# A change to a kernel

A Trainium2 kernel in Tile. Each change is traced through the code before it is run; then its result is given, and at the end why.

## The inputs

From the reference program:

~~~python
D_MODEL = 1024
BATCH = 1
SEQ = 512
DEPTH = 1
ROPE_THETA = 500000.0
POS_OFFSET_MAX = 4096
MLA_HEADS = 8
MLA_NOPE = 64
MLA_ROPE = 32
MLA_V = 64
Q_LORA = 256
KV_LORA = 128
ATTN_QBLOCK = 128
MOBA_HEADS = 8
MOBA_HD = 64
MOBA_ROT = MOBA_HD // 4
MOBA_BLOCK = 256
MOBA_TOPK = 3
MOBA_QCHUNK = 128
MIX_WIDTH = MLA_HEADS * MLA_V + MOBA_HEADS * MOBA_HD
IN_COLS = Q_LORA + KV_LORA + MLA_ROPE + 3 * MOBA_HEADS * MOBA_HD
N_EXPERTS = 32
MOE_TOPK = 4
D_FF = 1024
SWIGLU_LIMIT = 7.0
SWIGLU_ALPHA = 1.702
MOE_BLOCK = 128
DN_ALPHA = (2.0 * DEPTH) ** 0.25
DN_BETA = (8.0 * DEPTH) ** -0.25
kernel_name = 'hymba_mla_moba_gptoss_deepnorm'
~~~

The reference program's inputs, by name, type and shape:

~~~text
x: float32 [1, 512, 1024]
positions: int32 [1, 512]
w_in: float32 [1, 1024, 1952]
q_a_norm: float32 [1, 256]
w_q_b: float32 [1, 256, 768]
kv_a_norm: float32 [1, 128]
w_kv_b: float32 [1, 128, 1024]
w_o: float32 [1, 1024, 1024]
ln1_g: float32 [1, 1024]
ln1_b: float32 [1, 1024]
w_router: float32 [1, 1024, 32]
b_router: float32 [1, 32]
w_gate: float32 [1, 32, 1024, 1024]
b_gate: float32 [1, 32, 1024]
w_up: float32 [1, 32, 1024, 1024]
b_up: float32 [1, 32, 1024]
w_down: float32 [1, 32, 1024, 1024]
b_down: float32 [1, 32, 1024]
ln2_g: float32 [1, 1024]
ln2_b: float32 [1, 1024]
~~~

## The kernel

This version passes the check below. Parts that the changes do not touch are left out, as marked.

~~~python
import math
from contextlib import ExitStack
import numpy as np
import concourse.bass as bass
import concourse.tile as tile
from concourse import mybir
from concourse._compat import with_exitstack
F32 = mybir.dt.float32
F32R = mybir.dt.float32r
BF16 = mybir.dt.bfloat16
I32 = mybir.dt.int32
AF = mybir.ActivationFunctionType
ALU = mybir.AluOpType
AX = mybir.AxisListType
PSUM = bass.MemoryType.PSUM
DRAM = bass.MemoryType.DRAM
P = 128
T = 512
NT = T // P
D = 1024
KD = D // P
E = 32
FF = 1024
DN_ALPHA = 2.0 ** 0.25
NLARGE = 16
NFIX = 1
NEG = -1.0e30
NBMAX = 64
RANK_OF_STEP = [0, 1]
# ... lines 30 to 32 left out
LARGE = [r < NLARGE for r in RANK_OF_STEP]
_C = {}
def _const_array():
    cols = []
    def put(name, a):
        a = np.asarray(a, np.float32)
        off = sum(c.shape[1] for c in cols)
        _C[name] = (off, a.shape[1])
        cols.append(a)
    p = np.arange(P)
    put("ident", np.eye(P))
    put("iota", np.tile(np.arange(T)[None, :], (P, 1)))
    ia = (500000.0 ** (-np.arange(0, 32, 2) / 32.0)).astype(np.float32)
    ib = (500000.0 ** (-np.arange(0, 16, 2) / 16.0)).astype(np.float32)
    put("invrow", np.tile(np.concatenate([ia, ib])[None, :], (P, 1)))
# ... lines 48 to 55 left out
    put("keyrow", np.tile(key[None, :], (P, 1)))
# ... lines 57 to 64 left out
    put("seqrow", np.tile(seq[None, :], (P, 1)))
    put("iodup", np.tile(np.concatenate([np.arange(64)] * 2 + [np.arange(64, 96)] * 4)[None, :], (P, 1)))
    put("j64", np.tile((64.0 * np.arange(8))[None, :], (P, 1)))
    return np.ascontiguousarray(np.concatenate(cols, 1))
CONST = _const_array()
def _const_bf16():
    import ml_dtypes
    p = np.arange(P)
    a = np.concatenate([np.eye(P), np.where(p[None, :] <= p[:, None], 0.0, NEG), p[:, None] < p[None, :],
                        np.ones((P, P))], 1)
    return np.ascontiguousarray(a.astype(ml_dtypes.bfloat16))
CONSTB = _const_bf16()
@with_exitstack
def kernel_body(ctx: ExitStack, tc: tile.TileContext, a: dict, out: bass.AP, dbg=None):
    nc = tc.nc
    dbg = dbg or {}
    V, S, G, PE = nc.vector, nc.scalar, nc.gpsimd, nc.tensor
    cp = ctx.enter_context(tc.tile_pool(name="cp", bufs=1))
    ring = ctx.enter_context(tc.tile_pool(name="ring", bufs=8))
    dr = ctx.enter_context(tc.tile_pool(name="dr", bufs=1, space=DRAM))
    def rtile(name, dt=F32):
        return ring.tile([P, 4096], dt, tag="ring", name=name)
    NW = CONST.shape[1]
    x1d = dr.tile([T, D], F32, name="x1d")
    hxh, hxl = rtile("hxh", F32R), rtile("hxl", F32R)
    hq, hk, hwk, hwv, hat, hpt = (rtile(n) for n in ("hq", "hk", "hwk", "hwv", "hat", "hpt"))
    def k8(ap):
        return ap.rearrange("p (k t) -> p k t", k=KD)
# ... lines 93 to 101 left out
    cst = cp.tile([P, NW], F32, name="cst")
    def C(name):
        o, n = _C[name]
        return cst[:, o:o + n]
    post = cp.tile([P, NT], I32, name="post")
    gT = cp.tile([P, 3], F32, name="gT")
    cstb = cp.tile([P, 4, P], BF16, name="cstb")
    identb, cmaskb, ustrb, onesb = (cstb[:, i, :] for i in range(4))
    epst = cp.tile([P, 3], F32, name="epst")
    dumm = epst[:, 2:3]
    tokc = cp.tile([P, NT, 2], BF16, name="tokc")
# ... lines 113 to 127 left out
    ident = C("ident")
    V.memset(epst[:, 0:1], 1e-6)
    V.memset(epst[:, 1:2], 1e-5)
    pp = ctx.enter_context(tc.tile_pool(name="pp", bufs=8, space=PSUM))
    def bank(name):
        return pp.tile([P, 512], F32, tag="b", name=name)
    pE = tc.alloc_tile_pool(name="pE", bufs=1, side="right")
    qkT = pE.tile([P, 8, T], F32, name="qkT")
    vmo = pE.tile([P, NT, 512], F32, name="vmo")
    pB = tc.alloc_tile_pool(name="pB", bufs=1)
    def wsplit(src, n, name):
        h = pB.tile([P, 512], F32R, tag="wh", name="h" + name, bufs=3)
        l = pB.tile([P, 512], F32R, tag="wl", name="l" + name, bufs=3)
        S.copy(h[:, 0:n], src)
        V.tensor_tensor(l[:, 0:n], src, h[:, 0:n].bitcast(F32), ALU.subtract)
        return h, l
    def proj_k(ps, k, h, l, n, ts_=range(NT)):
        for t in ts_:
            o = ps[t][:, 0:n]
            tt = slice(t * P, (t + 1) * P)
            PE.matmul(o, xh[:, k, tt], h[:, 0:n], start=(k == 0), stop=False)
            PE.matmul(o, xh[:, k, tt], l[:, 0:n], start=False, stop=False)
            PE.matmul(o, xl[:, k, tt], h[:, 0:n], start=False, stop=(k == KD - 1))
    INV2PI = 1.0 / (2.0 * math.pi)
    MAGIC = 12582912.0
# ... lines 153 to 155 left out
        for dst, sh, off in ((sn, 0.0, 0.0), (cn, 0.25, math.pi / 2)):
# ... lines 157 to 167 left out
    cs = pB.tile([P, 2, NT, 24], F32, name="cs")
    posf = pB.tile([P, NT], F32, name="posf")
    ang = pB.tile([P, NT, 24], F32, name="ang")
    nb0 = pB.tile([P, NT, 24], F32, name="nb0")
    sins = []
    def trig():
        V.tensor_copy(posf, post)
        V.tensor_tensor(ang, posf.unsqueeze(2).to_broadcast([P, NT, 24]),
                        C("invrow").unsqueeze(1).to_broadcast([P, NT, 24]), ALU.mult)
        yield from sincos(ang, nb0, cs[:, 1], cs[:, 0])
        V.tensor_scalar(angT, posb_i, C("invT"), None, ALU.mult)
        yield from sincos(angT, nbT, sinT, cosT)
    angT = hk[:, 512:1024]
    nbT = hk[:, 1024:1536]
    sinT = pB.tile([P, T], F32, name="sinT")
    cosT = pB.tile([P, T], F32, name="cosT")
# ... lines 184 to 194 left out
    class Proj:
        def __init__(self):
            self.pend = []
            self.spl = {}
            self.left = 3 * KD * 2
            self.steps = self.gen()
        def adv(self, n=1):
            for _ in range(n):
                next(self.steps, None)
        def split(self, g):
            if g >= 3 * KD or g in self.spl:
                return
            if g == 2 * KD:
                assert prep_done[0]
                nc.sync.dma_start(wV, a["wB"][2])
            w = (wQ, wK, wV)[g // KD]
            self.spl[g] = wsplit(w[:, g % KD, :], 512, f"s{g}")
# ... lines 212 to 234 left out
        def evac(self, ci, t, ps):
# ... lines 236 to 238 left out
            tok = pB.tile([P, 512], F32, tag="tok", name=f"tok{ci}_{t}", bufs=4)
            S.activation(tok, ps, AF.Copy, scale=0.125 if ci == 0 else 1.0)
            tv = tok.rearrange("p (h d) -> p h d", h=8)
            u = pB.tile([P, 8, 2, 8], F32, tag="ropu", name=f"ru{ci}_{t}")
            w_ = pB.tile([P, 8, 2, 8], F32, tag="ropw", name=f"rw{ci}_{t}")
# ... lines 244 to 251 left out
            def tr():
                pt = bank(f"ptok{ci}_{t}")
                for j in range(4):
                    PE.transpose(pt[:, j * P:(j + 1) * P], tok[:, j * P:(j + 1) * P], ident)
                V.tensor_copy(qkT[:, ci * 4:ci * 4 + 4, t * P:(t + 1) * P],
                              pt.rearrange("p (j q) -> p j q", j=4))
            self.pend.append(tr)
    pj = Proj()
    lat = pB.tile([P, NT, 416], F32, name="lat")
    latT = pB.tile([P, 3, T], F32, name="latT")
    junk = pB.tile([P, 256], BF16, name="junk")
    ss = pB.tile([P, 2, NT], F32, name="ss")
    kro = pB.tile([P, NT, 4, 32], F32, name="kro")
    krt = pB.tile([P, 4, NT, 16], F32, name="krt")
    SC_A = 1.0 / math.sqrt(96.0)
# ... lines 267 to 270 left out
    for dst in sins:
# ... lines 272 to 334 left out
    class Unit:
        count = 0
        def __init__(self, pr, i, pool):
            self.pr, self.i, self.pool = pr, i, pool
            self.n = (i + 1) * P
            self.un = Unit.count
            Unit.count += 1
            self.tg = f"{pr}_{i}"
        def scores(self):
# ... lines 344 to 357 left out
            nmrs = pool.tile([P, 4], F32, tag="nm", name="nm" + tg, bufs=3)
            self.nm, self.rs = nmrs[:, 0:2], nmrs[:, 2:4]
            self.pb = pb0 if self.un % 2 else pool.tile([P, 2, T], F32, tag="pb", name="pb" + tg)
# ... lines 361 to 365 left out
        def norm(self):
            n = self.n
            V.reciprocal(self.rs, self.rs)
            for s in range(2):
                V.tensor_scalar(self.pb[:, s, :n], self.pb[:, s, :n], self.rs[:, s:s + 1], None, ALU.mult)
        def trans(self):
            n, i = self.n, self.i
            self.PT = PTb[self.un % 2]
            for s in range(2):
                pt = bank(f"pt{self.tg}_{s}")
                for j in range(i + 1):
                    PE.transpose(pt[:, j * P:(j + 1) * P], self.pb[:, s, j * P:(j + 1) * P], ident)
                if s == 0:
                    V.tensor_copy(self.PT[:, s, 0:n], pt[:, 0:n])
                else:
                    S.copy(self.PT[:, s, 0:n], pt[:, 0:n])
        def av(self):
            pr, i = self.pr, self.i
            pv = bank("av" + self.tg)
            v, hh = (vml, pr) if pr < 4 else (vmo, pr - 4)
            for j in range(i + 1):
                for s in range(2):
                    c0 = (2 * hh + s) * 64
                    PE.matmul(pv[64 * s:64 * s + 64, 0:P], v[:, j, c0:c0 + 64],
                              self.PT[:, s, j * P:(j + 1) * P], start=(j == 0), stop=(j == i))
            S.copy(attnT[:, pr, i * P:(i + 1) * P], pv[:, 0:P])
            if pr >= 4:
                moba_av[i] += 1
    pipe = [None, None]
    def run_units(units, fill, flush=False):
        for u in units + ([None, None] if flush else []):
            p1, p2_ = pipe
# ... lines 398 to 421 left out
        last = t == NT - 1
# ... lines 423 to 433 left out
    def mix_to(n):
        while mix_pos[0] < n and mix_step():
            pass
    def bfill(u, w):
        if u.pr >= 4 or u.i == 3:
            pj.adv(100)
            while pj.pend:
                pj.pend.pop(0)()
            if u.pr >= 4 and w:
                mix_to(min(3, u.pr - 3))
        else:
            pj.adv(1)
    run_units([Unit(pr, i, pB) for pr, i in seqB], bfill)
    pB.release()
    accp = ctx.enter_context(tc.tile_pool(name="accp", bufs=1))
    acc = accp.tile([P, NT, D], F32, name="acc")
    RT = accp.tile([P, NT, 5, E], BF16, name="RT")
    PG = accp.tile([P, NT, 2 * E], F32, name="PG")
    TTr = accp.tile([P, T], F32R, name="TT")
    TT = TTr.bitcast(F32)
    psel = accp.tile([96, E], BF16, name="psel")
    ordi = accp.tile([1, E], I32, name="ordi")
    nbi = accp.tile([1, 1], I32, name="nbi")
    cnt = accp.tile([P, E + 1], F32, name="cnt")
    rank = accp.tile([P, 1], F32, name="rank")
    capc = accp.tile([P, 1], F32, name="capc")
    nbc = accp.tile([P, 1], F32, name="nbc")
    b3 = accp.tile([96, 2, FF], BF16, name="b3")
    br = accp.tile([P, E], F32, name="br")
    maskd = accp.tile([P, NT, 4, E], BF16, name="maskd")
    pg = accp.tile([P, NT, 4, E], F32, name="pg")
    p2 = tc.alloc_tile_pool(name="p2", bufs=1)
    lng = p2.tile([P, 2, D], F32, name="lng")
    wr = p2.tile([P, KD, E], F32, name="wr")
# ... lines 468 to 471 left out
    def load_acc(t):
        nc.sync.dma_start(acc[:, t, :], a["x"][t * P:(t + 1) * P, :])
# ... lines 474 to 479 left out
    def wload(src, e, name, nchunk=1):
        sv = src[e].rearrange("o (p k) f -> p (o k f)", p=P)
        ts = []
        for h in range(2):
            w = rtile(f"{name}{h}")
            n = 4096 // nchunk
            for c in range(nchunk):
                nc.sync.dma_start(w[:, n * c:n * c + n], sv[:, 4096 * h + n * c:4096 * h + n * c + n])
            ts.append(w.rearrange("p (k f) -> p k f", k=4))
        return ts
    e0 = bass.ds(0, 1)
    early = [wload(a["w_gate"], e0, "wg0"), wload(a["w_up"], e0, "wu0")]
    def bias_prep(i):
        bs = bst[i]
        S.copy(b3[:, i], bs)
        V.tensor_tensor(bs[32:64], bs[32:64], b3[32:64, i], ALU.subtract)
        V.tensor_tensor(bs[64:96], bs[64:96], b3[64:96, i], ALU.subtract)
        yield
        S.copy(b3[32:64, i], bs[32:64])
        S.copy(b3[64:96, i], bs[64:96])
        yield
        V.tensor_tensor(bs[64:96], bs[64:96], b3[64:96, i], ALU.subtract)
        S.copy(b3[64:96, i], bs[64:96])
        yield
    def layer_norm(z, dst, gb, t, pool):
        st = pool.tile([P, 2, 6], F32, tag="lnst", name=f"lnst{t}", bufs=2)
        mv = pool.tile([P, 2], F32, tag="lnmv", name=f"lnmv{t}", bufs=2)
        nb = pool.tile([P, 1], F32, tag="lnnb", name=f"lnnb{t}", bufs=2)
# ... lines 508 to 521 left out
    iota = C("iota")
    def gen_ln(t):
        while t not in mix_done:
            yield
        z = acc[:, t, :]
        x1 = p2.tile([P, D], F32, tag="x1", name=f"x1_{t}")
# ... lines 528 to 531 left out
        x1T = p2.tile([P, KD, P], F32, tag="x1T", name=f"x1T{t}")
# ... lines 533 to 545 left out
        ls = p2.tile([P, P], F32, tag="ls", name=f"ls{t}")
        V.tensor_copy(ls, pl[:, 0:P])
        S.activation(z, x1, AF.Copy, scale=DN_ALPHA)
# ... lines 549 to 551 left out
        lg = p2.tile([P, E], F32, tag="lg", name=f"lg{t}")
# ... lines 553 to 556 left out
        mx = p2.tile([P, 8], F32, tag="mx8", name=f"mx8{t}")
        mi = p2.tile([P, 8], mybir.dt.uint32, tag="mi8", name=f"mi8{t}")
        tv = p2.tile([P, 4], F32, tag="tv", name=f"tv{t}")
        tsn = p2.tile([P, 2], F32, tag="ts", name=f"ts{t}")
        ts, nv0 = tsn[:, 0:1], tsn[:, 1:2]
        mif = p2.tile([P, 4], F32, tag="mif", name=f"mif{t}")
        eq = p2.tile([P, 4, E], F32, tag="eq", name=f"eq{t}")
# ... lines 564 to 586 left out
    def chain(*gs):
        for g in gs:
            yield from g
    lnq = chain(gen_ln(0), gen_ln(1), gen_ln(2), gen_ln(3))
    bq = chain(bias_prep(0), bias_prep(1))
    def cfill(u, w):
# ... lines 593 to 607 left out
        if u.i == 3 and q >= 4:
            next(lnq, None)
    run_units([Unit(pr, i, p2) for i in range(1, NT) for pr in range(4, 8)], cfill, True)
    S.activation(dumm, epst[:, 0:1], AF.Sqrt)
    if "attnT" in dbg:
        nc.sync.dma_start(dbg["attnT"], attnT)
    mix_to(KD * NT)
    early.append(wload(a["w_down"], e0, "wd0"))
    tk = C("tokid")
    G.tensor_copy(tokc[:, :, 0], tk[:, 0:NT])
    G.tensor_copy(tokc[:, :, 1], tk[:, NT:])
    G.tensor_copy(RT[:, :, 0, :], tk[:, 0:NT].unsqueeze(2).to_broadcast([P, NT, E]))
    G.tensor_copy(RT[:, :, 1, :], tk[:, NT:].unsqueeze(2).to_broadcast([P, NT, E]))
    for _ in lnq:
        pass
    p2.release()
    pE.release()
    p3 = ctx.enter_context(tc.tile_pool(name="p3", bufs=1))
    def ps_gu(name):
        return bank(name)
    def ps_tr(name):
        return bank(name).rearrange("p (a b) -> p a b", a=4)
    def ps_cb(name):
        return [bank(f"{name}c{c}") for c in range(2)]
    bd3 = p3.tile([96, D], F32R, name="bd3")
    Y = [p3.tile([P, 2, 512], F32R, name=f"Y{i}") for i in range(2)]
    Z = [p3.tile([P, 4, 256], F32R, name=f"Z{i}") for i in range(2)]
    ip = p3.tile([P, 2], F32, name="ip")
    iz = p3.tile([P, 4], F32, name="iz")
    Yo = [z_.rearrange("p a b -> p (a b)").rearrange("p (a b) -> p a b", a=2) for z_ in Z]
    ipo = iz[:, 0:2]
    def bdown_load():
        bds = []
        for h, tag in enumerate(("g512", "sg")):
            b = p3.tile([P, 512], F32, tag=tag, name=f"bds{h}")[0:96]
            for r in range(3):
                nc.sync.dma_start(b[32 * r:32 * r + 32], a["b_down"][:, 512 * h:512 * h + 512])
            bds.append(b)
        return bds
    def bdown_prep(bds):
        for h in range(2):
            hs = slice(512 * h, 512 * h + 512)
            S.copy(bd3[:, hs], bds[h])
            V.tensor_tensor(bd3[32:64, hs], bds[h][32:64], bd3[32:64, hs].bitcast(F32), ALU.subtract)
    def route_oh(n, posc, large):
        No = 256 if large else 128
        oh = p3.tile([P, NT, 256], BF16, tag="oh", name=f"oh{n}")
        V.tensor_tensor(oh[:, :, 0:No], C("iodup")[:, 0:No].unsqueeze(1).to_broadcast([P, NT, No]),
                        posc.to_broadcast([P, NT, No]), ALU.is_equal)
        return oh
    def route_tiles(n):
        xs = p3.tile([P, 2, 8], F32, tag="xs", name=f"xs{n}", bufs=3)
        ix = p3.tile([P, 2], F32, tag="ix", name=f"ix{n}", bufs=4)
        gt = p3.tile([P, 2], F32, tag="gt", name=f"gt{n}", bufs=4)
        ii = p3.tile([96, 1], I32, tag="ii", name=f"ii{n}", bufs=3)
        return xs, ix, gt, ii
    def route_mm(px, oh, rhs_t, large, n):
        for c in range(2 if large else 1):
            for t in range(NT):
                PE.matmul(px[:, 8 * c:8 * c + n], oh[:, t, 128 * c:128 * c + 128], rhs_t(t),
                          start=(t == 0), stop=(t == NT - 1))
    def gather(n, ii, ix, large):
        Cn = 96 if large else 64
        V.tensor_copy(ii[0:64], ix[0:64, 0:1])
        if large:
            V.tensor_copy(ii[64:96], ix[64:96, 1:2])
        xg = p3.tile([96, D], F32, tag="xg", name=f"xg{n}")
        G.indirect_dma_start(out=xg[0:Cn], out_offset=None, in_=x1d,
                             in_offset=bass.IndirectOffsetOnAxis(ap=ii[0:Cn], axis=0))
        return xg
    def route(n, oh, rhs_t, large):
        px = ps_tr(f"px{n}").rearrange("p a b -> p (a b)")
        route_mm(px, oh, rhs_t, large, 5)
        nx = 2 if large else 1
        xs, ix, gt, ii = route_tiles(n)
        V.tensor_copy(xs[:, 0:nx, 0:5], px[:, 0:16].rearrange("p (a b) -> p a b", a=2)[:, 0:nx, 0:5])
        V.tensor_tensor(ix[:, 0:nx], xs[:, 0:nx, 0], xs[:, 0:nx, 1], ALU.add)
        V.tensor_reduce(gt[:, 0:nx], xs[:, 0:nx, 2:5], AX.X, ALU.add)
        return gather(n, ii, ix, large), ix, gt
    def load_x(n, xg, large):
        Cn = 96 if large else 64
        xgT = p3.tile([P, KD, 96], F32, tag="xgT", name=f"xgT{n}", bufs=2)
        xv = xg.rearrange("n (p k) -> n k p", k=KD)
        for h in range(2):
            pt = ps_tr(f"pxg{n}{h}")
            for j in range(4):
                PE.transpose(pt[:, j, 0:Cn], xv[0:Cn, 4 * h + j, :], ident[0:Cn, 0:Cn])
            S.copy(xgT[:, 4 * h:4 * h + 4, 0:Cn], pt[:, :, 0:Cn])
        return xgT
    def mat64(ps, xt, w, sel, brow, rot=0, ks=range(KD)):
        for k in ks:
            for c in range(2):
                hf = c ^ rot
                PE.matmul(ps[64 * c:64 * c + 64, :], xt[:, k, 0:64], w[k // 4][:, k % 4, hf * 512:(hf + 1) * 512],
                          start=(k == 0), stop=(k == KD - 1 and brow is None))
        if brow is not None and ks[-1] == KD - 1:
            for c in range(2):
                PE.matmul(ps[64 * c:64 * c + 64, :], sel.to_broadcast([96, 64]), brow[:, c * 512:(c + 1) * 512],
                          start=False, stop=True)
    def mat32(o, xt, w, sel, brow, ks=range(KD)):
        for k in ks:
            for c in range(4):
                PE.matmul(o[32 * c:32 * c + 32, :], xt[:, k, 64:96], w[k // 4][:, k % 4, c * 256:(c + 1) * 256],
                          start=(k == 0), stop=False)
        if ks[-1] == KD - 1:
            for c in range(4):
                PE.matmul(o[32 * c:32 * c + 32, :], sel.to_broadcast([96, 32]), brow[:, c * 256:(c + 1) * 256],
                          start=False, stop=True)
    def matd32(ps, ht, wd, lam):
        for k in range(KD):
            for c in range(4):
                q = (c - lam) % 4
                PE.matmul(ps[32 * c:32 * c + 32, 0:256], ht[:, k, :], wd[k // 4][:, k % 4, q * 256:(q + 1) * 256],
                          start=(k == 0), stop=(k == KD - 1))
    def swi_g1(n, pgt, N):
        g = p3.tile([P, N], F32, tag=f"g{N}", name=f"g{n}")
        sg = p3.tile([P, 512], F32, tag="sg", name=f"sg{n}")[:, 0:N]
        V.tensor_scalar(g, pgt, 7.0, None, ALU.min)
        S.activation(sg, g, AF.Sigmoid, scale=1.702)
        return g, sg
    def swi_g2(g, sg):
        V.tensor_tensor(g, g, sg, ALU.mult)
    def swi_u(n, g, pup, N):
        u = p3.tile([P, 512], F32, tag="sg", name=f"u{n}") if N == 512 else \
            p3.tile([P, N], F32, tag=f"u{N}", name=f"u{n}")
        V.tensor_scalar(u, pup, 7.0, -7.0, ALU.min, ALU.max)
        V.scalar_tensor_tensor(u, u, 1.0, g, ALU.add, ALU.mult)
        return u
    class Combine:
        def __init__(self, pair, grp, t, first):
            self.pair, self.grp, self.t, self.first = pair, grp, t, first
        def prep(self):
            ts_ = slice(self.t * P, (self.t + 1) * P)
            self.ohp = p3.tile([P, 2, P], F32R, tag="ohp", name=f"ohp{self.pair}_{self.t}")
            for c in range(2):
                V.tensor_scalar(self.ohp[:, c, :], iota[:, ts_], ip[:, c:c + 1], None, ALU.is_equal)
            if self.grp is not None:
                self.ohz = p3.tile([P, 4, P], F32R, tag="ohz", name=f"ohz{self.pair}_{self.t}")
                for q in range(4):
                    V.tensor_scalar(self.ohz[:, q, :], iota[:, ts_], iz[:, q:q + 1], None, ALU.is_equal)
        def mm(self):
            ts_ = slice(self.t * P, (self.t + 1) * P)
            self.cb = cb = ps_cb(f"cb{self.pair}_{self.t}")
            if self.first:
                for c in range(2):
                    PE.matmul(cb[c], TTr[0:96, ts_], bd3[:, c * 512:(c + 1) * 512], start=True, stop=False)
            for c in range(2):
                for pi in range(2):
                    PE.matmul(cb[c], self.ohp[:, c, :], Y[pi][:, c, :],
                              start=(not self.first and pi == 0), stop=(self.grp is None and pi == 1))
            if self.grp is not None:
                for q in range(4):
                    for pi in range(2):
                        PE.matmul(cb[q // 2][:, (q % 2) * 256:(q % 2 + 1) * 256], self.ohz[:, q, :],
                                  Z[pi][:, q, :], start=False, stop=(pi == 1 and q % 2 == 1))
        def add(self):
            for c in range(2):
                av = acc[:, self.t, c * 512:(c + 1) * 512]
                V.tensor_tensor(av, av, self.cb[c], ALU.add)
    def combine_single(n, t):
        cb = ps_cb(f"cs{n}_{t}")
        ts_ = slice(t * P, (t + 1) * P)
        ohp = p3.tile([P, 2, P], F32R, tag="ohp", name=f"ohs{n}_{t}", bufs=1)
        for c in range(2):
            V.tensor_scalar(ohp[:, c, :], iota[:, ts_], ipo[:, c:c + 1], None, ALU.is_equal)
        for c in range(2):
            r = slice(64 * c, 64 * c + 64)
            for pi in range(2):
                PE.matmul(cb[c], ohp[r, c, :], Yo[pi][r, c, :], start=(pi == 0), stop=(pi == 1))
        for c in range(2):
            av = acc[:, t, c * 512:(c + 1) * 512]
            V.tensor_tensor(av, av, cb[c], ALU.add)
    def emit_y(pd, ix, gt, par, Yt, ipt):
        for c in range(2):
            r = slice(64 * c, 64 * c + 64)
            hf = c ^ par
            S.activation(Yt[0][r, hf, :], pd[r], AF.Copy, scale=gt[r, 0:1])
            V.scalar_tensor_tensor(Yt[1][r, hf, :], pd[r], gt[r, 0:1], Yt[0][r, hf, :].bitcast(F32),
                                   ALU.mult, ALU.subtract)
            V.tensor_copy(ipt[r, hf:hf + 1], ix[r, 0:1])
    def transpose_h(n, h):
        hT = p3.tile([P, KD, 64], F32, tag="hT", name=f"hT{n}")
        pt = ps_tr(f"pht{n}")
        for j in range(4):
            PE.transpose(pt[:, j, :], h[:, j * P:(j + 1) * P], ident)
        S.copy(hT.rearrange("p (c j) n -> p c j n", c=2), pt.rearrange("p j (c n) -> p c j n", c=2))
        return hT
    nop2 = lambda: None
    def step_small(n, par, xt, sel, wg, wu, wd, ix, gt, cbs, pre=nop2, mid=nop2):
        if cbs:
            cbs[0].prep()
        pre()
        pg_ = ps_gu(f"pg{n}")
        mat64(pg_, xt, wg, sel, b3[:, 0, :])
        g, sg = swi_g1(n, pg_, 512)
        mid()
        if cbs:
            cbs[0].mm()
            cbs[1].prep()
            cbs[0].add()
            cbs[1].mm()
        swi_g2(g, sg)
        if cbs:
            cbs[2].prep()
            cbs[1].add()
        pu_ = ps_gu(f"pu{n}")
        mat64(pu_, xt, wu, sel, b3[:, 1, :])
        h = swi_u(n, g, pu_, 512)
        if cbs:
            cbs[2].mm()
            cbs[3].prep()
        hT = transpose_h(n, h)
        if cbs:
            cbs[2].add()
            cbs[3].mm()
            cbs[3].add()
        pd = ps_gu(f"pd{n}")
        mat64(pd, hT, wd, None, None, par)
        emit_y(pd, ix, gt, par, Y, ip)
    def step_large(n, par, lam, xt, sel, wg, wu, wd, ix, gt, pre, mid, mid2):
        pre()
        pg_ = ps_gu(f"pg{n}")
        pgz = ps_gu(f"pgz{n}")
        mat64(pg_, xt, wg, sel, b3[:, 0, :], ks=range(0, 4))
        mat32(pgz[:, 0:256], xt, wg, sel, b3[:, 0, :], range(0, 4))
        mat64(pg_, xt, wg, sel, b3[:, 0, :], ks=range(4, KD))
        g, sg = swi_g1(n, pg_, 512)
        mat32(pgz[:, 0:256], xt, wg, sel, b3[:, 0, :], range(4, KD))
        swi_g2(g, sg)
        mid()
        gz, sgz = swi_g1(f"z{n}", pgz[:, 0:256], 256)
        pu_ = ps_gu(f"pu{n}")
        mat64(pu_, xt, wu, sel, b3[:, 1, :])
        swi_g2(gz, sgz)
        h = swi_u(n, g, pu_, 512)
        puz = ps_gu(f"puz{n}")
        mat32(puz[:, 0:256], xt, wu, sel, b3[:, 1, :], range(0, 4))
        hT = transpose_h(n, h)
        mat32(puz[:, 0:256], xt, wu, sel, b3[:, 1, :], range(4, KD))
        mid2()
        h32 = swi_u(f"z{n}", gz, puz[:, 0:256], 256)
        pd = ps_gu(f"pd{n}")
        mat64(pd, hT, wd, None, None, par, range(0, 5))
        hT3 = p3.tile([P, KD, 32], F32, tag="hT3", name=f"hT3{n}")
        pt = ps_tr(f"pht3{n}")
        for j in range(2):
            PE.transpose(pt[:, j, :], h32[:, j * P:(j + 1) * P], ident)
        S.copy(hT3.rearrange("p (q j) n -> p q j n", j=2),
               pt[:, 0:2, :].rearrange("p j (q n) -> p q j n", n=32))
        mat64(pd, hT, wd, None, None, par, range(5, KD))
        emit_y(pd, ix, gt, par, Y, ip)
        pd2 = ps_gu(f"pd2{n}")
        matd32(pd2, hT3, wd, lam)
        for c in range(4):
            r = slice(32 * c, 32 * c + 32)
            q = (c - lam) % 4
            S.activation(Z[0][r, q, :], pd2[r, 0:256], AF.Copy, scale=gt[r, 1:2])
            V.scalar_tensor_tensor(Z[1][r, q, :], pd2[r, 0:256], gt[r, 1:2], Z[0][r, q, :].bitcast(F32),
                                   ALU.mult, ALU.subtract)
            V.tensor_copy(iz[r, q:q + 1], ix[r, 1:2])
    def ov_mat(ps, xt, src, es, sel, brow):
        sv = src[es].rearrange("o (p k) f -> p (o k f)", p=P)
        w = [outb.rearrange("p (k f) -> p k f", k=4)] * 2
        for h in range(2):
            nc.sync.dma_start(outb, sv[:, 4096 * h:4096 * h + 4096])
            mat64(ps, xt, w, sel, brow, ks=range(4 * h, 4 * h + 4))
    def overflow(nv):
        tbd = dr.tile([NBMAX, P, 10], F32, name="tbd")
        ob = tailbuf[:, 2048:4096]
        tb = ob[:, 0:NBMAX * 10].rearrange("p (b f) -> p b f", f=10)
        ind = ob[:, 1024:1024 + NBMAX]
        t2 = ob[:, 1152:1152 + NBMAX]
        cum = ob[:, 1280:1281]
        cue = ob[:, 1281:1282]
        nb_ = ob[0:32, 1284:1285]
        us = ob[0:32, 1408:1536].rearrange("p (a e) -> p a e", a=4)
        on = ob[0:32, 1700:1700 + P]
        bi = iota[:, 0:NBMAX]
        V.memset(on, 1.0)
        V.memset(tb, 0.0)
        V.tensor_copy(us, ustrb[0:32, 0:32].unsqueeze(1).to_broadcast([32, 4, 32]))
        px = ps_tr("ovc").rearrange("p a b -> p (a b)")
        PE.matmul(px[:, 0:1], us.rearrange("p a e -> p (a e)"), nbc[0:32], start=True, stop=True)
        V.tensor_copy(cum, px[:, 0:1])
        V.tensor_tensor(cue, cum, nbc, ALU.add)
# ... lines 893 to 895 left out
        V.tensor_copy(tb[0:96, :, 8], ind[0:96])
        V.tensor_scalar(t2, bi, cum, 64.0, ALU.subtract, ALU.mult)
        V.tensor_scalar(t2, t2, capc, None, ALU.add)
        V.tensor_tensor(t2, t2, ind, ALU.mult)
        ps = ps_tr("ovs").rearrange("p a b -> p (a b)")
        PE.matmul(ps[:, 0:NBMAX], on, t2[0:32], start=True, stop=True)
        st_ = ob[:, 1600:1600 + NBMAX]
        V.tensor_copy(st_, ps[:, 0:NBMAX])
        V.tensor_scalar(t2, ind, C("eid"), None, ALU.mult)
        pe_ = ps_tr("ove").rearrange("p a b -> p (a b)")
        PE.matmul(pe_[:, 0:NBMAX], on, t2[0:32], start=True, stop=True)
        V.tensor_copy(tb[:, :, 9], pe_[:, 0:NBMAX])
        for t in range(NT):
            pa = ps_gu(f"ova{t}")
            PE.matmul(pa[:, 0:NBMAX], TT[96:128, t * P:(t + 1) * P], ind[96:128], start=True, stop=True)
            V.tensor_tensor(tb[:, :, t], pa[:, 0:NBMAX], st_, ALU.subtract)
            for r in (0, 64):
                pb_ = ps_gu(f"ovb{t}{r}")
                PE.matmul(pb_[:, 0:NBMAX], TT[r:r + 32, t * P:(t + 1) * P], ind[r:r + 32], start=True, stop=True)
                if r == 0:
                    V.tensor_copy(tb[:, :, 4 + t], pb_[:, 0:NBMAX])
                else:
                    V.tensor_tensor(tb[:, :, 4 + t], tb[:, :, 4 + t], pb_[:, 0:NBMAX], ALU.add)
        nc.sync.dma_start(tbd.rearrange("b p f -> p b f"), tb)
        with tc.For_i(0, nv, 1) as i:
            row = p3.tile([P, 10], F32, name="ovrow")
            nc.sync.dma_start(row, tbd[bass.ds(i, 1)].rearrange("o p f -> p (o f)"))
            ei = p3.tile([1, 1], I32, name="ovei")
            V.tensor_copy(ei, row[0:1, 9:10])
            e = nc.sync.value_load(ei, min_val=0, max_val=E - 1)
            es = bass.ds(e, 1)
            sel = p3.tile([96, 1], BF16, name="ovsel")
            V.tensor_copy(sel, row[0:96, 8:9])
            rt = p3.tile([P, NT, 5], BF16, name="ovrt")
            gr_ = p3.tile([P, NT], F32, name="ovgr")
            V.tensor_copy(rt[:, :, 0], RT[:, :, 0, 0])
            V.tensor_copy(rt[:, :, 1], RT[:, :, 1, 0])
            V.tensor_copy(rt[:, :, 2], row[:, 4:8])
            V.tensor_tensor(gr_, row[:, 4:8], rt[:, :, 2], ALU.subtract)
            V.tensor_copy(rt[:, :, 3], gr_)
            V.tensor_tensor(gr_, gr_, rt[:, :, 3], ALU.subtract)
            V.tensor_copy(rt[:, :, 4], gr_)
            xg, ix, gt = route(100, route_oh(100, row[:, 0:NT].unsqueeze(2), False), lambda t: rt[:, t, :], False)
            xt = load_x(100, xg, False)
            pg_ = ps_gu("ovpg")
            ov_mat(pg_, xt, a["w_gate"], es, sel, b3[:, 0, :])
            g, sg = swi_g1(100, pg_, 512)
            swi_g2(g, sg)
            pu_ = ps_gu("ovpu")
            ov_mat(pu_, xt, a["w_up"], es, sel, b3[:, 1, :])
            hT = transpose_h(100, swi_u(100, g, pu_, 512))
            pd = ps_gu("ovpd")
            ov_mat(pd, hT, a["w_down"], es, None, None)
            emit_y(pd, ix, gt, 0, Yo, ipo)
            for t in range(NT):
                combine_single(100, t)
    def lstep(s):
        e = nc.sync.value_load(ordi[0:1, s:s + 1], min_val=0, max_val=E - 1)
        es = bass.ds(e, 1)
        return (wload(a["w_gate"], es, f"wg{s}"), wload(a["w_up"], es, f"wu{s}"),
                wload(a["w_down"], es, f"wd{s}", 2 if s == E - 1 else 1))
    def roh(s):
        return route_oh(s, PG[:, :, s:s + 1], LARGE[s])
    def rstep(s, oh):
        return route(s, oh, lambda t: RT[:, t, :, s], LARGE[s])
    lam_of, nl = {}, 0
    for s in range(E):
# ... lines 963 to 965 left out
    px0 = bank("px0")
    route_mm(px0, oh0, lambda t: tokc[:, t, :], True, 2)
    xs0, ix0, gt0, ii0 = route_tiles(0)
    V.tensor_reduce(ix0, px0[:, 0:16].rearrange("p (a b) -> p a b", a=2)[:, :, 0:2], AX.X, ALU.add)
    xg0 = gather(0, ii0, ix0, True)
    bds = bdown_load()
    scr = p3.tile([P, 256], F32, tag="u256", name="scr")
    scr_off = [0]
    def sct(n, rows=P):
        o = scr_off[0]
        scr_off[0] += n
        return scr[0:rows, o:o + n]
# ... lines 978 to 984 left out
    for t in range(NT):
        PE.transpose(ptt[:, t * P:(t + 1) * P], pg[:, t].rearrange("p a e -> p (a e)"), ident)
    V.tensor_copy(cnt, pc[:, 0:E + 1])
    krow = sct(E)
# ... lines 989 to 996 left out
    pcol = sct(E, E)
    V.tensor_scalar(pcol, C("seqrow")[0:E], rank[0:E], None, ALU.is_equal)
    po = bank("po")
    PE.matmul(po[0:1, 0:E], C("eid")[0:E, :], pcol, start=True, stop=True)
    V.tensor_scalar(psel, C("seqrow")[0:96], rank[0:96], None, ALU.is_equal)
    V.tensor_scalar(pbk, C("seqblk"), rank, None, ALU.is_equal)
    V.tensor_copy(ordi, po[0:1, 0:E])
    V.tensor_tensor(TTr[64:96], ptt[64:96], TT[64:96], ALU.subtract)
    xts = {0: load_x(0, xg0, True)}
    ppg = bank("ppg").rearrange("p (t c) -> p t c", t=NT)[:, :, 0:2 * E]
    for t in range(NT):
        PE.matmul(ppg[:, t, :], TT[:, t * P:(t + 1) * P], pbk, start=True, stop=True)
    V.tensor_copy(PG, ppg)
    gs = PG[:, :, E:2 * E]
    gr = p3.tile([P, NT, E], F32, tag="g256", name="gr")
    V.tensor_copy(RT[:, :, 2, :], gs)
    V.tensor_tensor(gr, gs, RT[:, :, 2, :], ALU.subtract)
    V.tensor_copy(RT[:, :, 3, :], gr)
    V.tensor_tensor(gr, gr, RT[:, :, 3, :], ALU.subtract)
    V.tensor_copy(RT[:, :, 4, :], gr)
    bdown_prep(bds)
    oh1 = roh(1)
    def late_prep():
        pxg = bank("pxg0")
        route_mm(pxg, oh0, lambda t: RT[:, t, 2:5, 0], True, 3)
        V.tensor_reduce(gt0, pxg[:, 0:16].rearrange("p (a b) -> p a b", a=2)[:, :, 0:3], AX.X, ALU.add)
        V.tensor_scalar(capc, rank, float(NLARGE), 32.0, ALU.is_lt, ALU.mult)
        V.tensor_scalar(capc, capc, 64.0, None, ALU.add)
        ov = sct(1)
        V.tensor_tensor(ov, cnt[:, E:E + 1], capc, ALU.subtract)
        nbj = sct(8)
        V.tensor_scalar(nbj, C("j64"), ov, None, ALU.is_lt)
        V.tensor_reduce(nbc, nbj, AX.X, ALU.add)
        nbb = sct(1, E).bitcast(BF16)[:, 0:1]
        V.tensor_copy(nbb, nbc[0:E])
        pn = bank("pn")
        PE.matmul(pn[0:1, 0:1], nbb, onesb[0:E, 0:1], start=True, stop=True)
        V.tensor_copy(nbi, pn[0:1, 0:1])
    routed = {0: (xg0, ix0, gt0)}
    weights = {0: early}
    queue = []
    grp_ready = []
    ohs = {}
    def tail_setup():
        nc.sync.dma_start(gb2[:, 0, :], a["ln2_g"].partition_broadcast(P))
        nc.sync.dma_start(gb2[:, 1, :], a["ln2_b"].partition_broadcast(P))
    for s in range(E):
        if s + 1 < E:
            weights[s + 1] = lstep(s + 1)
        if s == E - 1:
            tailbuf, outb = rtile("tailbuf"), rtile("outb")
            gb2 = tailbuf[:, 0:2048].rearrange("p (a d) -> p a d", a=2)
            tail_setup()
            nv = nc.values_load(nbi[0:1, 0:1], min_val=0, max_val=NBMAX)
            with tc.If(nv > 0):
                overflow(nv)
        wg, wu, wd = weights.pop(s)
        xg, ix, gt = routed.pop(s)
        def ld(s=s):
            if s + 1 < E:
                xts[s + 1] = load_x(s + 1, routed[s + 1][0], LARGE[s + 1])
            if s + 2 < E:
                routed[s + 2] = rstep(s + 2, ohs.pop(s + 2))
        def oh_(s=s):
            if s + 2 < E:
                ohs[s + 2] = roh(s + 2)
        lam = lam_of.get(s)
        args = (xts.pop(s), psel[:, s:s + 1], wg, wu, wd, ix, gt)
        if s == 0:
            def mid0():
                routed[1] = rstep(1, oh1)
                oh_()
                late_prep()
            step_large(s, 0, 0, *args, nop2, mid0, ld)
        elif lam is None:
            step_small(s, s % 2, *args, queue, oh_, ld)
            queue = []
        else:
            assert not queue
            step_large(s, s % 2, lam % 4, *args, oh_, ld, nop2)
        if lam is not None and (lam % 4 == 3 or lam == NLARGE - 1):
            grp_ready.append(lam // 4)
        if s % 2 == 1:
            g_ = grp_ready.pop(0) if grp_ready else None
            queue = [Combine(s // 2, g_, t, s == 1) for t in range(NT)]
        if "step" in dbg and s + 1 == dbg["step"]:
            break
    assert all(q_.grp is None for q_ in queue)
    pz = {}
    def acc_to_psum(t):
        pz[t] = ps_cb(f"cbz{t}")
        for c in range(2):
            PE.matmul(pz[t][c], ident, acc[:, t, c * 512:(c + 1) * 512], start=True, stop=False)
    def finish(t):
        q_ = queue[t]
        for c in range(2):
            for pi in range(2):
                PE.matmul(pz[t][c], q_.ohp[:, c, :], Y[pi][:, c, :], start=False, stop=(pi == 1))
    def ln2(t):
        z = pz[t]
        st = p3.tile([P, 2, 6], F32, tag="lnst", name=f"lnst2{t}", bufs=2)
        mv = p3.tile([P, 2], F32, tag="lnmv", name=f"lnmv2{t}", bufs=2)
        nb = p3.tile([P, 2], F32, tag="lnnb", name=f"lnnb2{t}", bufs=2)
        o = outb[:, t * D:(t + 1) * D]
        for h in range(2):
            V.bn_stats(st[:, h, :], z[h])
        V.bn_aggr(mv, st)
        S.activation(nb[:, 0:1], mv[:, 1:2], AF.Sqrt, scale=1.0, bias=epst[:, 1:2])
        V.reciprocal(nb[:, 0:1], nb[:, 0:1])
        V.tensor_scalar(nb[:, 1:2], mv[:, 0:1], nb[:, 0:1], -1.0, ALU.mult, ALU.mult)
        return z, nb, o
    def ln2_apply(t, z, nb, o):
        for h in range(2):
            hs = slice(512 * h, 512 * h + 512)
            S.activation(o[:, hs], z[h], AF.Identity, scale=nb[:, 0:1], bias=nb[:, 1:2])
            G.tensor_tensor(o[:, hs], o[:, hs], gb2[:, 0, hs], ALU.mult)
            V.tensor_tensor(o[:, hs], o[:, hs], gb2[:, 1, hs], ALU.add)
            nc.sync.dma_start(out[t * P:(t + 1) * P, hs], o[:, hs])
    if "step" in dbg:
        return
    S.activation(dumm, epst[:, 0:1], AF.Sqrt)
    queue[0].prep()
    acc_to_psum(0)
    acc_to_psum(1)
    prev = None
    for t in range(NT):
        finish(t)
        if t + 2 < NT:
            acc_to_psum(t + 2)
        if t + 1 < NT:
            queue[t + 1].prep()
        cur = (t,) + ln2(t)
        if prev is not None:
            ln2_apply(*prev)
        prev = cur
    ln2_apply(*prev)
def host_arrays(x, positions, w_in, q_a_norm, w_q_b, kv_a_norm, w_kv_b, w_o, ln1_g, ln1_b,
                w_router, b_router, w_gate, b_gate, w_up, b_up, w_down, b_down, ln2_g, ln2_b):
    f = np.ascontiguousarray
    x2 = np.asarray(x)[0]
    wi = np.asarray(w_in)[0].reshape(KD, P, 1952).transpose(1, 0, 2)
    wq = np.asarray(w_q_b)[0].reshape(2, P, 8, 96).transpose(1, 0, 2, 3)
    rope = wq[..., 64:]
    wqb = np.concatenate([wq[..., :64], rope, rope[..., 16:], rope[..., :16]], -1).reshape(P, 2, 1024)
    wkv = np.asarray(w_kv_b)[0].reshape(P, 8, 128)
    wkvb = np.concatenate([wkv[..., :64].reshape(P, 512), wkv[..., 64:].reshape(P, 512)], -1)
    pos = np.asarray(positions)[0]
    return {
        "x": f(x2),
        "xT": f(x2.T.reshape(KD, P, T).transpose(1, 0, 2)),
        "positions": f(pos[None, :]),
        "pos_tok": f(pos.reshape(NT, P).T),
        "consts": CONST,
        "constb": CONSTB.reshape(P, 4, P),
        "wA": f(wi[:, :, 0:416]),
        "wB": f(np.stack([wi[:, :, 416 + 512 * i:416 + 512 * (i + 1)] for i in range(3)])),
        "gT": f(np.concatenate([np.asarray(q_a_norm)[0].reshape(2, P).T, np.asarray(kv_a_norm)[0].reshape(1, P).T], 1)),
        "wqb": f(wqb),
        "wkvb": f(wkvb),
        "w_o": f(np.asarray(w_o)[0].reshape(KD, P, D).transpose(1, 0, 2).reshape(P, KD * D)),
        "ln1_g": f(np.asarray(ln1_g)), "ln1_b": f(np.asarray(ln1_b)),
        "ln2_g": f(np.asarray(ln2_g)), "ln2_b": f(np.asarray(ln2_b)),
        "w_router": f(np.asarray(w_router)[0].reshape(KD, P, E).transpose(1, 0, 2)),
        "b_router": f(np.asarray(b_router)),
        "w_gate": f(np.asarray(w_gate)[0]), "b_gate": f(np.asarray(b_gate)[0]),
        "w_up": f(np.asarray(w_up)[0]), "b_up": f(np.asarray(b_up)[0]),
        "w_down": f(np.asarray(w_down)[0].reshape(E, KD, P, D).transpose(0, 2, 1, 3).reshape(E, FF, D)),
        "b_down": f(np.asarray(b_down)[0]),
    }
def kernel(**inputs):
# ... lines 1167 to 1169 left out
    arrs = host_arrays(**{k: np.asarray(v) for k, v in inputs.items()})
    nc = _bacc.Bacc("TRN2", target_bir_lowering=False, num_devices=1)
    aps = {k: nc.dram_tensor(k, v.shape, mybir.dt.from_np(v.dtype), kind="ExternalInput").ap()
           for k, v in arrs.items()}
    o = nc.dram_tensor("out_0_dram", (T, D), F32, kind="ExternalOutput").ap()
# ... lines 1175 to 1179 left out
~~~

## The check

Each version is built for the chip and then run in the instruction-level simulator with its race detector on. The run must end, and the outputs must be finite and agree with the reference within bounds. A version can fail by a data race, a semaphore race, a deadlock, NaN or inf, wrong values, a read of memory that it has not written, or a refusal by the build. The simulator fills memory that was never written with NaN and refuses most reads of bytes that still belong to an earlier tile. Tile gives a tile its slot at its first write; tiles of one tag take their slots in the order in which the code first writes them, while other ready work may be reordered; a deadlock over slots is found when the kernel is built.

## Change 1, to the kernel above

~~~diff
--- before.py
+++ after.py
@@ -793,19 +793,19 @@
         S.copy(hT.rearrange("p (c j) n -> p c j n", c=2), pt.rearrange("p j (c n) -> p c j n", c=2))
         return hT
     nop2 = lambda: None
-    def step_small(n, par, xt, sel, wg, wu, wd, ix, gt, cbs, pre=nop2, mid=nop2):
+    def step_small(n, par, xt, sel, wg, wu, wd, ix, gt, cbs, pre=nop2, mid=nop2, last=False):
         if cbs:
             cbs[0].prep()
         pre()
         pg_ = ps_gu(f"pg{n}")
         mat64(pg_, xt, wg, sel, b3[:, 0, :])
         g, sg = swi_g1(n, pg_, 512)
-        mid()
         if cbs:
             cbs[0].mm()
             cbs[1].prep()
             cbs[0].add()
             cbs[1].mm()
+        mid()
         swi_g2(g, sg)
         if cbs:
             cbs[2].prep()
@@ -823,7 +823,12 @@
             cbs[3].add()
         pd = ps_gu(f"pd{n}")
         mat64(pd, hT, wd, None, None, par)
-        emit_y(pd, ix, gt, par, Y, ip)
+        if last:
+            emit_last(pd, ix, gt, par)
+            for c in range(2):
+                V.tensor_copy(ip[64 * c:64 * c + 64, c:c + 1], ix[64 * c:64 * c + 64, 0:1])
+        else:
+            emit_y(pd, ix, gt, par, Y, ip)
     def step_large(n, par, lam, xt, sel, wg, wu, wd, ix, gt, pre, mid, mid2):
         pre()
         pg_ = ps_gu(f"pg{n}")
@@ -1032,6 +1037,103 @@
         pn = bank("pn")
         PE.matmul(pn[0:1, 0:1], nbb, onesb[0:E, 0:1], start=True, stop=True)
         V.tensor_copy(nbi, pn[0:1, 0:1])
+    def emit_last(pd, ix, gt, par):
+        for c in range(2):
+            r = slice(64 * c, 64 * c + 64)
+            hf = c ^ par
+            if c and par:
+                V.tensor_scalar(Yl[r, hf, :], pd[r], gt[r, 0:1], None, ALU.mult)
+            else:
+                S.activation(Yl[r, hf, :], pd[r], AF.Copy, scale=gt[r, 0:1])
+    def step_last(xt, sel, wg, wu, wd, ix, gt):
+        n = E - 1
+        ohl = [p3.tile([P, 2, P], F32, tag="ohp", name="ohl0")]
+        ohl += [ohl_[:, 2 * i:2 * i + 2, :] for ohl_ in
+                (p3.tile([P, 4, P], F32, tag="ohz", name="ohl1"),) for i in range(2)]
+        ohl.append(p3.tile([P, 2, P], F32, tag="u256", name="ohl3"))
+        for c in range(2):
+            r = slice(64 * c, 64 * c + 64)
+            V.tensor_copy(ip[r, 1 - c:2 - c], ix[r, 0:1])
+        pg_ = ps_gu(f"pg{n}")
+        mat64(pg_, xt, wg, sel, b3[:, 0, :])
+        g, sg = swi_g1(n, pg_, 512)
+        S.activation(dumm, epst[:, 0:1], AF.Sqrt)
+        for t in range(NT):
+            for c in range(2):
+                V.tensor_scalar(ohl[t][:, c, :], iota[:, t * P:(t + 1) * P], ip[:, c:c + 1], None, ALU.is_equal)
+        swi_g2(g, sg)
+        pu_ = ps_gu(f"pu{n}")
+        mat64(pu_, xt, wu, sel, b3[:, 1, :])
+        h = swi_u(n, g, pu_, 512)
+        pz = {}
+        def acc_to_psum(t):
+            pz[t] = ps_cb(f"cbz{t}")
+            for c in range(2):
+                PE.matmul(pz[t][c], ident, acc[:, t, c * 512:(c + 1) * 512], start=True, stop=False)
+        def finish(t):
+            for c in range(2):
+                PE.matmul(pz[t][c], ohl[t][:, c, :], Yl[:, c, :], start=False, stop=True)
+        acc_to_psum(0)
+        hT = transpose_h(n, h)
+        acc_to_psum(1)
+        acc_to_psum(2)
+        pd = ps_gu(f"pd{n}")
+        mat64(pd, hT, wd, None, None, 1)
+        emit_last(pd, ix, gt, 1)
+        mvs, post_ = {}, []
+        def stats(t):
+            st = p3.tile([P, 2, 6], F32, tag="lnst", name=f"lnst2{t}", bufs=2)
+            mv = p3.tile([P, 2], F32, tag="lnmv", name=f"lnmv2{t}", bufs=2)
+            nb = p3.tile([P, 2], F32, tag="lnnb", name=f"lnnb2{t}", bufs=2)
+            for hh in range(2):
+                V.bn_stats(st[:, hh, :], pz[t][hh])
+            V.bn_aggr(mv, st)
+            S.activation(nb[:, 0:1], mv[:, 1:2], AF.Sqrt, scale=1.0, bias=epst[:, 1:2])
+            mvs[t] = mv, nb
+        def apply(t):
+            mv, nb = mvs[t]
+            z = pz[t]
+            V.reciprocal(nb[:, 0:1], nb[:, 0:1])
+            if modes[t] != "AA":
+                V.scalar_tensor_tensor(nb[:, 1:2], mv[:, 0:1], -1.0, nb[:, 0:1], ALU.mult, ALU.mult)
+            for hh in range(2):
+                hs = slice(512 * hh, 512 * hh + 512)
+                o = outb[:, t * D + 512 * hh:t * D + 512 * hh + 512]
+                gg, bb = gb2[:, 0, hs], gb2[:, 1, hs]
+                ov = out[t * P:(t + 1) * P, hs]
+                if modes[t][hh] == "A":
+                    V.scalar_tensor_tensor(o, z[hh], mv[:, 0:1], gg, ALU.subtract, ALU.mult)
+                    V.scalar_tensor_tensor(o, o, nb[:, 0:1], bb, ALU.mult, ALU.add)
+                    nc.sync.dma_start(ov, o)
+                    continue
+                S.activation(o, z[hh], AF.Identity, scale=nb[:, 0:1], bias=nb[:, 1:2])
+                G.tensor_tensor(o, o, gg, ALU.mult)
+                if modes[t][hh] == "C":
+                    G.tensor_tensor(o, o, bb, ALU.add)
+                    nc.sync.dma_start(ov, o)
+                else:
+                    def add(o=o, bb=bb, ov=ov):
+                        V.tensor_tensor(o, o, bb, ALU.add)
+                        nc.sync.dma_start(ov, o)
+                    post_.append(add)
+        modes = ("CB", "CB", "AB", "AA")
+        finish(0)
+        finish(1)
+        acc_to_psum(3)
+        finish(2)
+        finish(3)
+        stats(0)
+        stats(1)
+        apply(0)
+        stats(2)
+        apply(1)
+        while post_:
+            post_.pop(0)()
+        stats(3)
+        apply(2)
+        while post_:
+            post_.pop(0)()
+        apply(3)
     routed = {0: (xg0, ix0, gt0)}
     weights = {0: early}
     queue = []
@@ -1061,6 +1163,8 @@
             if s + 2 < E:
                 ohs[s + 2] = roh(s + 2)
         lam = lam_of.get(s)
+        if s == E - 2:
+            Yl = p3.tile([P, 2, 512], F32, tag="xgl", name="Yl")
         args = (xts.pop(s), psel[:, s:s + 1], wg, wu, wd, ix, gt)
         if s == 0:
             def mid0():
@@ -1068,8 +1172,10 @@
                 oh_()
                 late_prep()
             step_large(s, 0, 0, *args, nop2, mid0, ld)
+        elif s == E - 1:
+            step_last(*args)
         elif lam is None:
-            step_small(s, s % 2, *args, queue, oh_, ld)
+            step_small(s, s % 2, *args, queue, oh_, ld, s == E - 2)
             queue = []
         else:
             assert not queue
@@ -1081,55 +1187,8 @@
             queue = [Combine(s // 2, g_, t, s == 1) for t in range(NT)]
         if "step" in dbg and s + 1 == dbg["step"]:
             break
-    assert all(q_.grp is None for q_ in queue)
-    pz = {}
-    def acc_to_psum(t):
-        pz[t] = ps_cb(f"cbz{t}")
-        for c in range(2):
-            PE.matmul(pz[t][c], ident, acc[:, t, c * 512:(c + 1) * 512], start=True, stop=False)
-    def finish(t):
-        q_ = queue[t]
-        for c in range(2):
-            for pi in range(2):
-                PE.matmul(pz[t][c], q_.ohp[:, c, :], Y[pi][:, c, :], start=False, stop=(pi == 1))
-    def ln2(t):
-        z = pz[t]
-        st = p3.tile([P, 2, 6], F32, tag="lnst", name=f"lnst2{t}", bufs=2)
-        mv = p3.tile([P, 2], F32, tag="lnmv", name=f"lnmv2{t}", bufs=2)
-        nb = p3.tile([P, 2], F32, tag="lnnb", name=f"lnnb2{t}", bufs=2)
-        o = outb[:, t * D:(t + 1) * D]
-        for h in range(2):
-            V.bn_stats(st[:, h, :], z[h])
-        V.bn_aggr(mv, st)
-        S.activation(nb[:, 0:1], mv[:, 1:2], AF.Sqrt, scale=1.0, bias=epst[:, 1:2])
-        V.reciprocal(nb[:, 0:1], nb[:, 0:1])
-        V.tensor_scalar(nb[:, 1:2], mv[:, 0:1], nb[:, 0:1], -1.0, ALU.mult, ALU.mult)
-        return z, nb, o
-    def ln2_apply(t, z, nb, o):
-        for h in range(2):
-            hs = slice(512 * h, 512 * h + 512)
-            S.activation(o[:, hs], z[h], AF.Identity, scale=nb[:, 0:1], bias=nb[:, 1:2])
-            G.tensor_tensor(o[:, hs], o[:, hs], gb2[:, 0, hs], ALU.mult)
-            V.tensor_tensor(o[:, hs], o[:, hs], gb2[:, 1, hs], ALU.add)
-            nc.sync.dma_start(out[t * P:(t + 1) * P, hs], o[:, hs])
     if "step" in dbg:
         return
-    S.activation(dumm, epst[:, 0:1], AF.Sqrt)
-    queue[0].prep()
-    acc_to_psum(0)
-    acc_to_psum(1)
-    prev = None
-    for t in range(NT):
-        finish(t)
-        if t + 2 < NT:
-            acc_to_psum(t + 2)
-        if t + 1 < NT:
-            queue[t + 1].prep()
-        cur = (t,) + ln2(t)
-        if prev is not None:
-            ln2_apply(*prev)
-        prev = cur
-    ln2_apply(*prev)
 def host_arrays(x, positions, w_in, q_a_norm, w_q_b, kv_a_norm, w_kv_b, w_o, ln1_g, ln1_b,
                 w_router, b_router, w_gate, b_gate, w_up, b_up, w_down, b_down, ln2_g, ln2_b):
     f = np.ascontiguousarray
~~~

### Trace

1. Hunks in order.
   - `step_small`: gains `last`; `mid()` moves below `cbs[1].mm()`; the end picks `emit_last` plus `ip` copies, or `emit_y`.
   - New `emit_last` and `step_last`: they use tags `ohp`, `ohz`, `u256`, `lnst`, `lnmv`, `lnnb`, and PSUM tag `b`.
   - Loop, s = 30: `Yl = p3.tile([P, 2, 512], F32, tag="xgl", name="Yl")`, a new tag.
   - Dispatch: s = 31 goes to `step_last`; s = 30 passes `last=True`.
   - The old tail (`queue[t].prep`, `finish`, `ln2`, `ln2_apply`) is removed.

2. Are steps 30 and 31 really small? RANK_OF_STEP is left out. At s = 29 `queue` is filled with four Combines, and a large step asserts `not queue`, so 30 is small. If 31 were large it would carry lam 15, put a group in `grp_ready`, and the old assertion `q_.grp is None` would have failed. Step 31 is therefore small, and the dispatch drops no 32-token part.

3. Do `Yl` and `ip` get full coverage?
   - Step 30, par 0: c=0 writes `Yl[0:64,0]` and `ip[0:64,0]`; c=1 writes `Yl[64:128,1]` and `ip[64:128,1]`.
   - Step 31, par 1: `hf = c ^ 1` writes `Yl[0:64,1]` and `Yl[64:128,0]`; `V.tensor_copy(ip[r, 1 - c:2 - c], ix[r, 0:1])` writes `ip[0:64,1]` and `ip[64:128,0]`.
   - `mat64(pd, hT, wd, None, None, 1)` puts half `c ^ 1` in rows 64c, which matches.
   All four quarters are written before `finish`. Pair 14's preps precede step 30's `ip` writes in the code, so Tile orders them as write after read.

4. Moving `mid()`: at s = 30 `ld` loads xT for 31, and `oh_` and `rstep` do nothing since s+2 = 32. At a middle s = 16, `cbs[0].prep/mm/add`, `cbs[1].prep/mm`, then `load_x` and `rstep`. Live banks then: `pg` (already read by `swi_g1`) and the pair `cb1`, then the two pxg banks in turn and px. That is at most 6 of 8, and none needs a bank whose reader is behind it. No cycle shows.

5. Banks in `step_last`, 8 slots: pg 1, pu 2, cbz0 3 and 4, pht 5, cbz1 6 and 7, cbz2 takes 8 and pg's slot after `swi_g1`, and pd takes pu's after `swi_u` (or pht's after its copy). Then 6 cbz + pd are held. cbz3 needs two: one spare, and pd's after `emit_last`, which precedes `acc_to_psum(3)`. Each cbz group is alone in its bank: `start=True` with ident, then `finish` with stop. The zero region of one bank cannot clear another's bits.

6. Operands. `ohl` and `Yl` are F32 on both sides of the matmul, as are ident and `acc`. GpSimd takes only `o`, `gg`, `bb`, all SBUF. `V.scalar_tensor_tensor(o, z[hh], mv[:, 0:1], gg, ...)` has one PSUM tensor input, within the one-PSUM-input limit the Trainium skill gives in "PSUM — Partial Sum Buffer". Mode A computes (z−mean)·g·rstd + b; modes B and C do z·rstd − mean·rstd, then g and b. Both are right. For "AA" `nb[:,1:2]` is never read.

7. Tag reuse. `lnst` etc. have bufs=2: stats(2) comes after apply(0), stats(3) after apply(1), which closes the lifetimes in code order. `ohp` takes over from `cbs[3]` of step 30, whose matmul precedes; `ohz` and `u256` follow large-step users. `overflow` uses `ipo` and `Yo`, so neither `ip` nor `Yl`. The removed blocks carried no explicit wait.

8. Space: `xgl` is a new tag in `p3`, 2·512·4 = 4096 bytes per partition, and no tag goes away (`xg`, `Y`, `Z`, `ohp`, `ohz` all stay in use). Is there room? In bytes:
   - ring: 8 · 16384 = 131072.
   - accp: acc 16384, RT 1280, PG 1024, TT 2048, psel 64, ordi 128, nbi 4, cnt 132, rank/capc/nbc 12, b3 4096, br 128, maskd 1024, pg 2048; sum 28372.
   - p3: bd3 4096, Y 8192, Z 8192, oh 2048, xg 4096, xgT 2·3072 = 6144, ohp 1024, ohz 2048, hT 2048, hT3 1024, g512 2048, sg 2048, g256 1024, u256 1024; sum 45056. Small tiles (xs 192, ix 32, gt 32, ii 12, ip 8, iz 16, ln 128, overflow rows 102) add 522: 45578.

9. cp: `_const_array` is partly left out, so only a floor comes from the widths that uses fix: ident 128, iota 512, invrow 24, iodup 256, j64 8, tokid 2·NT = 8, seqblk 64 (`pbk` feeds 2E columns), seqrow 32, eid 1, invT 1; 1034 columns, 4136 bytes. With post 16, gT 12, cstb 1024, epst 12, tokc 16: 5216. keyrow and other unseen constants only add.

10. Floor before the change: 131072 + 28372 + 5216 + 45578 = 210238. "SBUF — State Buffer" in the Trainium skill puts the usable size near 208 KiB after the 16 KiB descriptor scratch, that is 212992. The old kernel fits with at most 2754 to spare. After: 214334, at least 1342 over.

11. Could anything release room? `p2` and `pE` are released already before `p3`; the ring, `accp` and `cp` live to the end. `hT3`, `xg` and `Z` are idle by step 30, but their tags keep their own slots in `p3`, and `Yl` does not carry one of their tags. Padding of tiles would only raise the sum. The doubt is the exact limit: the page says "≈208 KiB", and the old total gives no bound on what lies above.

12. Weighing: data flow, banks, tags and arithmetic close in steps 2 to 7. The one thing that does not close is the `xgl` slot, which goes past the usable partition by about 1.3 KiB on a floor estimate. That would be met at slot allocation, before any run. The forecast is a refusal for lack of SBUF space.

Verdict before the run: the build refuses it (chance of passing: 24 in 100).

### Result

The version was refused by the build.

~~~text
ValueError: Not enough space for pool "p3" with 49.0625 kb per partition, max_allocated=0 in MemoryType.SB. There was 46.6875 kb per partition left
  Pool allocated at kernel.py:625
  line 1235, in kernel: kernel_body(tc, aps, o)
~~~

## Trying a fix

Steps 8 to 10 found it: the new `xgl` slot of 4 KiB lifts `p3` to 49.0625 KiB where 46.6875 remain, 2.375 short. The old need, 45.0625, fits. `Yl` needs idle storage that `overflow` leaves alone: `Y[0]`; sharing tag `xg` would collide with `gather` there.

~~~diff
--- before.py
+++ after.py
@@ -1165,5 +1165,5 @@
         lam = lam_of.get(s)
         if s == E - 2:
-            Yl = p3.tile([P, 2, 512], F32, tag="xgl", name="Yl")
+            Yl = Y[0].bitcast(F32)
         args = (xts.pop(s), psel[:, s:s + 1], wg, wu, wd, ix, gt)
         if s == 0:
~~~

`p3` falls back to 45.0625 KiB, under 46.6875. `Y[0]` is last read by pair 14's combines in step 30, ahead of `emit_last`; Tile orders the overwrite after them, and `overflow` uses only `Yo`. All four quarters are rewritten before `finish`. Risks: the three-dimensional bitcast of an F32R tile, and a bank or slot fault in `step_last` that the refusal hid; steps 5 and 7 count against the latter. Chance of passing: 86 in 100.

The patched version was refused by the build.

~~~text
DOES NOT COMPILE: [INTERNAL_ERROR] [NCC_INLA001] Unhandled exception with message: === BIR verification failed ===
Reason: Instruction output is consumed by FP32r matmult I-3101 but is not rounded to FP32r
Instruction: I-9555
Opcode: Activation
Instruction Source: (Activation: I-9555)Source Kernel "kernel:"File "kernel.py",line 1047
Output index: 0
Argument AP:
Access Pattern: [[1024,64],[1,512]]
Offset: 0
Memory Location: {Y0_2387}@SB<0,185632>(128x4096)#Internal DebugInfo: <Y0_2387||[128, 2, 512]>
[cut]
~~~

### A second try, on top of the first

The space refusal is gone; the first patch fell short in how it took the storage, and another fault shows, which the patch made. The message, cut after the stack's start, names the Activation at line 1047, `emit_last`, which writes 64 partitions of 512 elements into `Y0_2387`. FP32r matmul I-3101 consumes that location; likely it is a combine reading `Y[pi]`. Through `Y[0].bitcast(F32)` the product is stored unrounded in an F32R tile. Writing it as F32R would lose the low part that `emit_y` keeps in `Y[1]`. The repair has to keep the 4096 bytes but give `Yl` its own F32 tile: tag `Y0` on `Yl` lets it follow `Y0` in one slot, as F32 weights follow `hxh` in the ring.

~~~diff
--- before.py
+++ after.py
@@ -631,5 +631,5 @@
         return [bank(f"{name}c{c}") for c in range(2)]
     bd3 = p3.tile([96, D], F32R, name="bd3")
-    Y = [p3.tile([P, 2, 512], F32R, name=f"Y{i}") for i in range(2)]
+    Y = [p3.tile([P, 2, 512], F32R, tag=f"Y{i}", name=f"Y{i}") for i in range(2)]
     Z = [p3.tile([P, 4, 256], F32R, name=f"Z{i}") for i in range(2)]
     ip = p3.tile([P, 2], F32, name="ip")
@@ -1165,5 +1165,5 @@
         lam = lam_of.get(s)
         if s == E - 2:
-            Yl = Y[0].bitcast(F32)
+            Yl = p3.tile([P, 2, 512], F32, tag="Y0", name="Yl")
         args = (xts.pop(s), psel[:, s:s + 1], wg, wu, wd, ix, gt)
         if s == 0:
~~~

`Yl` becomes a separate F32 location, read only by F32 matmuls, and `p3` stays at 45.0625 KiB. Its first write, in step 30's `emit_last`, follows the last combine that reads `Y[0]`; nothing touches `Y[0]` later, so the slot changes hands without a cycle. Risks: a verifier that goes by address, though ring tiles already mix F32R and F32, and a fault in `step_last` not yet reached. Both look small. Chance of passing: 86 in 100.

The patched version passed the check.

The pass confirms that `p3` fits and that a separate F32 tile under tag `Y0` satisfies the verifier; nothing was run on a chip. The patch cures the fault for the check and drops no part of the change. The combines that read `Y[0]` already precede step 30's last matmul in the code. The run does not show that the branch with `overflow` was taken, and the moved `mid()` was not tested alone.

## Why change 1 failed

The deciding rule, that a pool must fit in what the partition has left, comes from the first message. Every tag of `p3` keeps its own slots for the pool's life, so idle tags free nothing. Before the change the pool needed 46144 bytes and had 1664 to spare.

The second message gives another rule: the output of an Activation into a tile that FP32r matmuls read must be rounded to FP32r. `Y[0]` met it before because `emit_y` wrote the F32R tile itself. A new F32 tile in the same slot is a location of its own, which no FP32r matmul reads.

On a chip. The build refuses this version, so no program exists and nothing reaches a chip.

The trace in hindsight. The forecast was right; step 8 asked the question and step 10 decided it.

Step 8 is short: "Small tiles ... add 522" counts bare bytes, while padded to 32 they take 1088, so `p3` held 46144 before, not 45578. Step 12's "about 1.3 KiB" holds as the floor it was called; by the message the excess is 2432 bytes, 2.375 KiB.

Step 7 is false in "`ohz` and `u256` follow large-step users": `ohz` is written by `Combine.prep`, which only `step_small` calls. Its "`ohp` takes over from `cbs[3]` of step 30" is false too: at s = 31 `overflow` comes before `step_last`, and its `combine_single` writes tag `ohp` in between. The patched version passes with these tags unchanged.

Step 11 is false in "`hT3`, `xg` and `Z` are idle by step 30". In step 30 `ld` reads `xg` for step 31, and `overflow` may then write `xg` and `Z`, the latter through `Yo`. `Y` does fall idle, once step 30's combines have read it, and step 11 does not list it.

Step 9 used a floor because `_const_array` is partly left out. Step 4's s = 16 needs no left-out line: every odd step fills `queue` and a large step asserts it empty, so each even step from 2 on is small. The result settles step 11's doubt about the limit.

To carry over. When a change adds a tile under a new tag to an SBUF pool, add the pool up in bytes per partition, with each tag's largest tile padded to 32 and taken `bufs` times, and compare the sum with what the partition has left. Before reusing an existing tag instead, list every later writer of that tag and every later reader of the tile it replaces, rarely taken branches included. Where the new data is not rounded to FP32r, reuse the slot through a new tile of the right dtype, not by writing through a bitcast of a tile that FP32r matmuls read.
